# A change to a kernel

A Trainium2 kernel in raw Bass. Each change is traced through the code before it is run; then its result is given, and at the end why.

## The inputs

From the reference program:

~~~python
D_MODEL = 1024
BATCH = 1
SEQ = 256
DEPTH = 2
N_A_LAYERS = DEPTH // 2
N_B_LAYERS = DEPTH - N_A_LAYERS
LRU_WIDTH = D_MODEL
LRU_HEADS = 8
LRU_BLOCK = LRU_WIDTH // LRU_HEADS
CONV_WIDTH = 4
LRU_C = 8.0
ATTN_HEADS = 16
ATTN_HEAD_DIM = 64
ATTN_WIDTH = ATTN_HEADS * ATTN_HEAD_DIM
Q_BLOCK = 128
PEER_HEADS = 8
PEER_NKEYS = 128
PEER_EXPERTS = PEER_NKEYS * PEER_NKEYS
PEER_TOPK = 16
PEER_QDIM = 256
PEER_HALF = PEER_QDIM // 2
PEER_CHUNK = 128
PLE_DIM = 256
EPS = 1e-6
DEPTH_2 = 1
D_ATTN = D_MODEL // 2
HEAD_DIM_A = 64
N_HEADS_A = D_ATTN // HEAD_DIM_A
DILATED_PAIRS = ((128, 1), (512, 4), (2048, 16))
D_REC = D_MODEL - D_ATTN
HGRN_EXPAND = 128
N_HEADS_R = D_REC // HGRN_EXPAND
HEAD_DIM_R = D_REC // N_HEADS_R
HGRN_CHUNK = 32
D_FORGET = N_HEADS_R * HGRN_EXPAND
D_IN = 3 * D_ATTN + 2 * D_FORGET + 2 * D_REC
N_EXPERTS = 32
TOP_K = 4
D_FF = D_MODEL
SWIGLU_LIMIT = 7.0
SWIGLU_ALPHA = 1.702
MOE_BLOCK = 128
_drawn_inputs = setup_inputs
def setup_inputs(seed=0):
    out = dict(first_inputs(seed))
    for name, value in second_inputs(seed + 1).items():
        if name != "x":
            out[name + "_2"] = value
    return out
def setup_inputs(seed=0):
    import zlib
    import numpy as np
    out = dict(_drawn_inputs(seed))
    spreads = {}
    factors = {'a_b_r': 5.425,
     'a_b_i': 5.209,
     'norm_ffn': 2.799,
     'norm_ple': 4.641,
     'hgrn_lb_2': 3.028,
     'hgrn_norm_w_2': 2.674,
     'g_post_ffn_2': 3.97,
     'b_router_2': 2.669,
     'b_gu_2': 8.0,
     'b_down_2': 8.0}
    for name, (base, spread) in spreads.items():
        noise = np.random.default_rng([zlib.crc32(name.encode()), seed]).standard_normal(out[name].shape)
        drawn = base * np.exp(spread * noise) if base else spread * noise
        out[name] = __import__('jax').numpy.asarray(drawn.astype(out[name].dtype))
    for name, factor in factors.items():
        out[name] = (out[name] * factor).astype(out[name].dtype)
    return out
~~~

## The kernel

This version passes the check below. Parts that the changes do not touch are left out, as marked.

~~~python
from contextlib import ExitStack
import numpy as np
import concourse.bass as bass
from concourse import mybir
F32 = mybir.dt.float32
F32R = mybir.dt.float32r
U32 = mybir.dt.uint32
I32 = mybir.dt.int32
ALU = mybir.AluOpType
ACT = mybir.ActivationFunctionType
AX = mybir.AxisListType
P = 128
T = 256
TT = T // P
D = 1024
KC = D // P
EPS = 1e-6
HEADS = 16
PH = 8
NK = 128
TOPK = 16
E2 = 32
DIL_HEADS = 8
REC_HEADS = 4
CHUNK = 32
RING = 2
UNIT = 512
UNITS = 8
PARTS = 3
SLOT = 4096
NEG = -3.0e38
SC = 0.125
STREAM = (
# ... lines 34 to 40 left out
    ("moe", 6, ("D", "D", "D", "DAAA", "A", "A")),
)
BLOCK_TILES = 9
def stream_plan():
    first, ends, engine, nth, unit = {}, [], [], [], {}
    count = {"A": 0, "D": 0, "-": 0}
    for stage, slots, who in STREAM:
        first[stage] = len(ends)
        if stage.startswith(("peer_u", "peer_v")):
            unit[stage] = UNITS * 32 * len(unit)
        for s in range(slots):
            for e in (who[s] if isinstance(who, tuple) else who):
                count[e] += 1
                engine.append(e)
                nth.append(count[e])
            ends.append(len(engine))
    return first, ends, engine, nth, unit
VECS = ("norm_mix0", "norm_mix1", "kv_norm", "norm_ffn0", "norm_ffn1", "norm_ple0", "norm_ple1", "final_norm",
# ... lines 59 to 61 left out
V = {n: i for i, n in enumerate(VECS)}
C_MASK, C_TRI, C_ONES, C_NEG, C_CNT, C_REC, C_RESET = 0, 384, 512, 640, 1024, 1408, 1536
C_IOTA32, C_END = 1792, 1824
def constant_tables():
    k = np.arange(P)[:, None]
    q = np.arange(P)[None, :]
    one = np.ones((P, P), np.float32)
    strict = (k < q).astype(np.float32)
    mask = np.concatenate([strict, one, strict], 1)
    tri = (k > q).astype(np.float32)
    def count(q0, k0):
        d = (q0 + k) - (k0 + q)
        n = ((d >= 0) & (d <= 128)).astype(np.float32)
        n += ((d >= 0) & (d % 4 == 0) & (d <= 512))
        n += ((d >= 0) & (d % 16 == 0) & (d <= 2048))
        return n.astype(np.float32)
    cnt = np.concatenate([count(0, 0), count(128, 0), count(128, 128)], 1)
    neg = np.where(cnt > 0, 0.0, -1e30).astype(np.float32)
    rec = ((k // CHUNK == q // CHUNK) & (k <= q)).astype(np.float32)
    reset = np.tile((np.arange(T) % CHUNK != 0).astype(np.float32), (P, 1))
    iota = np.tile(np.arange(32, dtype=np.float32), (P, 1))
    small = np.concatenate([np.eye(P, dtype=np.float32), np.tile(np.arange(P, dtype=np.float32), (P, 1))], 1)
    late = np.concatenate([mask, tri, one, neg, cnt, rec, reset, iota], 1)
    assert late.shape[1] == C_END
    return small, late
def build(nc, d):
    FIRST, ENDS, TILE_ENGINE, TILE_NTH, FIRST_UNIT = stream_plan()
    SPLIT = {FIRST[k] + s: FIRST_UNIT[k] + UNITS * s for k in FIRST_UNIT for s in range(32)}
    def tile0(stage):
        s = FIRST[stage]
        return ENDS[s - 1] if s else 0
    with ExitStack() as ctx:
        def sb(name, shape, dt=F32):
            return ctx.enter_context(nc.sbuf_tensor(name, shape, dt))
        def sem(name):
            return ctx.enter_context(nc.semaphore(name))
        ring = sb("ring", [P, RING, SLOT])
        big = sb("big", [P, 32768])
        def region(at, *shape):
            n = int(np.prod(shape))
            v = big[:, at:at + n]
            if len(shape) == 2:
                return v.rearrange("p (a b) -> p a b", a=shape[0])
            if len(shape) == 3:
                return v.rearrange("p (a b c) -> p a b c", a=shape[0], b=shape[1])
            return v
# ... lines 108 to 115 left out
        ident = small[:, 0:P]
        iota = small[:, P:2 * P]
# ... lines 118 to 137 left out
        psum = ctx.enter_context(nc.psum_tensor("psum", [P, 8, 512], F32))
        def V8(name):
            return vecs[:, V[name], :]
        hs = region(0, TT, D)
# ... lines 142 to 165 left out
        late = region(12288, C_END)
# ... lines 167 to 200 left out
        bgu = region(4096, 2 * E2, 16)
        bdn = region(5120, D)
        wr = region(6144, KC, E2)
        br = region(6400, E2)
        rank = region(6464, TT, 66)
        G2 = region(6600, TT, 66)
        member = region(6740, TT, E2)
        G = region(6820, TT, E2)
        logit = region(6890, TT, E2)
        gT = region(6960, T)
        tk = region(7220, 64)
        tki = region(7290, 16).bitcast(U32)
        most = region(7310, E2)
        blocks = region(7350, 1).bitcast(I32)
        actT = region(8192, KC, P)
        xgT = region(9216, KC, P)
        S = region(10240, TT, P)
        SG = region(10496, TT, P)
        SGT = region(10752, T)
        Y = region(11008, D)
        xg = region(14336, 2, 2, P)
        sgm = region(14848, 2, 2, P)
        lin = region(15360, 2, 2, P)
        row2 = region(16384, D)
        acc = region(18432, TT, D)
        loaded = [sem(f"half_loaded{i}") for i in range(2 * RING)]
        half_done = sem("half_done")
# ... lines 228 to 232 left out
        tile_done = sem("tile_done")
        act_took = sem("act_took")
        dve_took = sem("dve_took")
# ... lines 236 to 260 left out
        moe_loaded, logits_done, gexp2_in, gexp2_out, g_ready, gT_done, gT_ready, bd_done, act_ready, sig_ready = [
            sem(f"moe_{n}") for n in ("loaded", "logits", "exp_in", "exp_out", "gates", "gates_turned", "gatesT",
                                      "bias_out", "act", "sigmoid")]
        blocks_ready, first_S, gather0_done, gather0_taken, S_ready, moe_done = [sem(f"moe_{n}") for n in (
            "blocks", "first_onehot", "gather0_done", "gather0_taken", "onehot", "done")]
        member_ready, ranks_done = sem("moe_member"), sem("moe_ranks")
# ... lines 267 to 269 left out
        def _(sp):
            sp.dma_start(h[:], d["x"][0].rearrange("(a p) d -> p a d", p=P)).then_inc(x_loaded, 16)
            def half(n, f, src, words=SLOT):
                at = f * words // 2
                sp.dma_start(ring[:, n % RING, at:at + words // 2], src[:, at:at + words // 2]).then_inc(
                    loaded[2 * (n % RING) + f], 16)
            def load(n, src, words=SLOT):
                b = n - RING
                for f in range(2):
                    if b in SPLIT:
                        sp.wait_ge(part_room, SPLIT[b] + UNITS // 2 * (f + 1) + PARTS - 1)
                    elif b >= 0 and f == 0:
                        sp.wait_ge(tile_done, ENDS[b])
                    half(n, f, src, words)
            def plain(stage, w):
                for s in range(w.shape[0]):
                    load(FIRST[stage] + s, w[s])
# ... lines 287 to 313 left out
            n0 = FIRST["moe"]
            w = d["moe"]
            for s in range(RING):
                load(n0 + s, w[0, s])
            sp.wait_ge(blocks_ready, 1)
            n = sp.value_load(blocks[0:1, 0:1], min_val=E2, max_val=2 * E2)
            def turn_of(s, i, src):
                sp.wait_ge(half_done, i * 6 + (s + 7))
                half(n0 + s, 0, src)
                sp.wait_ge(tile_done, i * BLOCK_TILES + ENDS[n0 + s])
                half(n0 + s, 1, src)
            with sp.Fori(0, n - 1) as i:
                for s in range(4):
                    turn_of(s, i, w[i % E2, s + 2])
                for s in range(4, 6):
                    turn_of(s, i, w[(i + 1) % E2, s - 4])
            for s in range(4):
                turn_of(s, n - 1, w[E2 - 1, s + 2])
# ... lines 332 to 335 left out
        def _(pe):
            def slot_in(n, extra=0, halves=(0, 1)):
                for f in halves:
                    pe.wait_ge(loaded[2 * (n % RING) + f], extra + 16 * (n // RING + 1))
                return ring[:, n % RING, :]
# ... lines 341 to 365 left out
            def turn(i, src=hs):
                pe.wait_ge(hs_ready, 2 * (i + 1))
                for b in range(4):
                    for k in range(2):
                        for t in range(TT):
                            c = (2 * b + k) * P
                            mm = pe.transpose(psum[:, 4 + b, k * T + t * P:k * T + (t + 1) * P],
                                              src[:, t, c:c + P], ident)
                    mm.then_inc(turned, 1)
# ... lines 375 to 381 left out
            pe.sem_inc(half_done, 6)
# ... lines 383 to 540 left out
            def spread(i):
                pe.wait_ge(diag_ready, i + 1)
                for k in range(KC):
                    mm = pe.matmul(psum[:, 4 + k // 4, (k % 4) * P:(k % 4 + 1) * P], late[:, C_ONES:C_ONES + P],
                                   diag[:, k, :], start=True, stop=True)
                mm.then_inc(row_done, 1)
# ... lines 547 to 643 left out
            pe.wait_ge(moe_loaded, 80)
# ... lines 645 to 656 left out
            pe.matmul(psum[:, 3, 2 * E2:3 * E2], ones, member[:, 0], start=True, stop=False)
            pe.matmul(psum[:, 3, 2 * E2:3 * E2], ones, member[:, 1], start=False, stop=True).then_inc(ranks_done, 1)
# ... lines 659 to 661 left out
            def gather(bank):
                for k in range(KC):
                    for t in range(TT):
                        mm = pe.matmul(psum[:, bank(k // 4), (k % 4) * P:(k % 4 + 1) * P], hs[:, t, k * P:(k + 1) * P],
                                       S[:, t, :], start=(t == 0), stop=(t == TT - 1))
                    if k % 4 == 3:
                        yield mm
            pe.wait_ge(first_S, 1)
            for mm in gather(lambda b: 5 + b):
                mm.then_inc(gather0_done, 1)
            pe.wait_ge(gather0_taken, 2)
# ... lines 673 to 676 left out
            def scatter(stop):
                for t in range(TT):
                    for c in range(2):
                        mm = pe.matmul(psum[:, 4 + 2 * t + c, :], SGT[:, t * P:(t + 1) * P], Y[:, c * 512:(c + 1) * 512],
                                       start=False, stop=stop, skip_group_check=True)
                return mm
            n0, m0 = FIRST["moe"], tile0("moe")
            n = pe.value_load(blocks[0:1, 0:1], min_val=E2, max_val=2 * E2)
            with pe.Fori(0, n) as i:
                def free(m):
                    j = m - m0
                    if j < 3:
                        pe.wait_ge(act_took, i * 5 + (TILE_NTH[m + 6] - 5))
                    elif TILE_ENGINE[m - 3] == "A":
                        pe.wait_ge(act_took, i * 5 + TILE_NTH[m - 3])
                    else:
                        pe.wait_ge(dve_took, i * 4 + TILE_NTH[m - 3])
                for s in range(4):
                    free(m0 + s)
                    for f in range(4):
                        if f % 2 == 0:
                            w = slot_in(n0 + s, i * 48, (f // 2,)).rearrange("p (g k f) -> p g k f", g=4, k=KC)
                        for k in range(KC):
                            mm = pe.matmul(psum[:, (m0 + s) % 3, f * P:(f + 1) * P], w[:, f, k, :],
                                           xgT[:, k, :], start=(k == 0), stop=(k == KC - 1))
                        if f == 1:
                            mm.then_inc(half_done, 1)
                    mm.then_inc(tile_done, 1)
                    if s == 0:
                        pe.wait_ge(act_took, i * 5 + (TILE_NTH[m0 + 8] - 5))
                        scatter(False)
                pe.wait_ge(S_ready, i + 1)
                free(m0 + 4)
                for t in range(TT):
                    mm = pe.transpose(psum[:, (m0 + 4) % 3, t * P:(t + 1) * P], SG[:, t, :], ident)
                mm.then_inc(tile_done, 1)
                free(m0 + 5)
                free(m0 + 6)
                for mm in gather(lambda b: (m0 + 5 + b) % 3):
                    mm.then_inc(tile_done, 1)
                pe.wait_ge(act_ready, i * 4 + 4)
                for s in range(4, 6):
                    m = m0 + 3 + s
                    free(m)
                    for k in range(KC):
                        if k % 4 == 0:
                            w = slot_in(n0 + s, i * 48, (k // 4,)).rearrange("p (k f) -> p k f", k=KC)
                        mm = pe.matmul(psum[:, m % 3, :], actT[:, k, :], w[:, k, :], start=(k == 0), stop=(k == KC - 1))
                        if k == 3:
                            mm.then_inc(half_done, 1)
                    mm.then_inc(tile_done, 1)
            pe.wait_ge(act_took, n * 5 + (TILE_NTH[m0 + 8] - 5))
# ... lines 729 to 731 left out
        def _(act):
            act.dma_start(small[:], d["small"]).then_inc(small_loaded, 16)
            act.dma_start(vecs[:], d["vecs"]).then_inc(small_loaded, 16)
            def tile_in(m, plus=0):
                act.wait_ge(tile_done, plus + (m + 1))
                return psum[:, m % 3, :]
            def root(i):
                act.wait_ge(var_ready, i + 1)
                act.activation(std[:], ms[:], ACT.Sqrt).then_inc(std_ready, 1)
            def two(x):
                return x.rearrange("p (a b) -> p a b", a=2)
# ... lines 743 to 916 left out
            for b in range(2):
                act.wait_ge(gather0_done, b + 1)
                act.activation(xgT[:, 4 * b:4 * b + 4, :], psum[:, 5 + b, :].rearrange("p (a b) -> p a b", a=4),
                               ACT.Copy).then_inc(gather0_taken, 1)
            m = tile0("moe")
            act.wait_ge(blocks_ready, 1)
            n = act.value_load(blocks[0:1, 0:1], min_val=E2, max_val=2 * E2)
            with act.Fori(0, n) as i:
                for s in range(4):
                    act.wait_ge(dve_took, i * 4 + TILE_NTH[m + s])
                    act.activation(sgm[:, s % 2], xg[:, s % 2], ACT.Sigmoid, scale=1.702).then_inc(sig_ready, 1)
                act.activation(SGT, tile_in(m + 4, i * BLOCK_TILES)[:, 0:T], ACT.Copy).then_inc(act_took, 1)
                for b in range(2):
                    act.activation(xgT[:, 4 * b:4 * b + 4, :],
                                   tile_in(m + 5 + b, i * BLOCK_TILES).rearrange("p (a b) -> p a b", a=4),
                                   ACT.Copy).then_inc(act_took, 1)
                for c in range(2):
                    act.activation(Y[:, c * 512:(c + 1) * 512], tile_in(m + 7 + c, i * BLOCK_TILES),
                                   ACT.Copy).then_inc(act_took, 1)
            root(10)
        @block.vector
        def _(dve):
            def tile_in(m, plus=0):
                dve.wait_ge(tile_done, plus + (m + 1))
                return psum[:, m % 3, :]
            def two(x):
                return x.rearrange("p (a b) -> p a b", a=2)
            def wide(v, n):
                return v.unsqueeze(2).to_broadcast([P, v.shape[1], n])
# ... lines 946 to 1248 left out
            def spread(i, vec, row=row):
                for k in range(KC):
                    j = dve.tensor_scalar(diag[:, k, :], ident, vec[:, k:k + 1], None, ALU.mult)
                j.then_inc(diag_ready, 1)
                dve.wait_ge(row_done, i + 1)
                dve.tensor_copy(row.rearrange("p (a b) -> p a b", a=2), psum[:, 4:6, :])
                dve.drain()
# ... lines 1256 to 1389 left out
            m = tile0("mix_out")
# ... lines 1391 to 1441 left out
            dve.drain()
# ... lines 1443 to 1455 left out
            dve.memset(rank[:, :, 2 * E2:66], -1.0)
            dve.memset(G2[:, :, 2 * E2:66], 0.0)
            for t in range(TT):
                dve.scalar_tensor_tensor(rank[:, t, 0:E2], ranks[:, t, :], 1.0, member[:, t, :], ALU.add, ALU.mult)
                dve.tensor_copy(G2[:, t, 0:E2], G[:, t, :])
                dve.tensor_copy(G2[:, t, E2:2 * E2], G[:, t, :])
            dve.tensor_reduce(most[:, 0:1], psum[:, 3, 2 * E2:3 * E2], AX.X, ALU.max)
            dve.drain()
            for t in range(TT):
                dve.tensor_scalar(rank[:, t, 0:E2], rank[:, t, 0:E2], -1.0, None, ALU.add)
            dve.tensor_scalar(most[:, 1:2], most[:, 0:1], P + 0.5, float(E2), ALU.is_gt, ALU.mult)
            dve.drain()
            for t in range(TT):
                dve.tensor_scalar(rank[:, t, E2:2 * E2], rank[:, t, 0:E2], -float(P), None, ALU.add)
            dve.tensor_scalar(most[:, 2:3], most[:, 1:2], float(E2), None, ALU.add)
            dve.drain()
            dve.tensor_copy(blocks, most[:, 2:3])
            for t in range(TT):
                dve.tensor_scalar(S[:, t, :], iota, rank[:, t, 0:1], None, ALU.is_equal)
            dve.wait_ge(gT_done, 1)
            dve.tensor_copy(gT[0:E2, :], psum[0:E2, 4, 0:T])
            dve.drain().then_inc(first_S, 1)
            dve.drain().then_inc(blocks_ready, 1)
            m = tile0("moe")
            rflat, gflat = (v.rearrange("p a b -> p (a b)") for v in (rank, G2))
            bflat = bgu.rearrange("p a b -> p (a b)")
            n = dve.value_load(blocks[0:1, 0:1], min_val=E2, max_val=2 * E2)
            with dve.Fori(0, n) as i:
                for s in range(4):
                    x = tile_in(m + s, i * BLOCK_TILES)
                    for f in range(2):
                        dve.tensor_scalar(xg[:, s % 2, f, :], x[:, f * P:(f + 1) * P],
                                          bflat[:, bass.ds(i * 16 + (2 * s + f), 1)], 7.0, ALU.add, ALU.min)
                    for f in range(2):
                        j = dve.tensor_scalar(lin[:, s % 2, f, :], x[:, (2 + f) * P:(3 + f) * P],
                                              bflat[:, bass.ds(i * 16 + (8 + 2 * s + f), 1)], 7.0, ALU.add, ALU.min)
                    j.then_inc(dve_took, 1)
                    dve.drain()
                    if s == 0:
                        for t in range(TT):
                            dve.tensor_scalar(S[:, t, :], iota, rflat[:, bass.ds(i + (t * 66 + 1), 1)], None, ALU.is_equal)
                            dve.tensor_scalar(SG[:, t, :], iota, rflat[:, bass.ds(i + t * 66, 1)],
                                              gflat[:, bass.ds(i + t * 66, 1)], ALU.is_equal, ALU.mult)
                        dve.drain().then_inc(S_ready, 1)
                    dve.tensor_scalar(lin[:, s % 2], lin[:, s % 2], -7.0, 1.0, ALU.max, ALU.add)
                    dve.drain()
                    dve.tensor_tensor(lin[:, s % 2], lin[:, s % 2], xg[:, s % 2], ALU.mult)
                    dve.drain()
                    dve.wait_ge(sig_ready, i * 4 + (s + 1))
                    dve.tensor_tensor(actT[:, 2 * s:2 * s + 2, :], lin[:, s % 2], sgm[:, s % 2], ALU.mult).then_inc(act_ready, 1)
# ... lines 1506 to 1513 left out
        def _(pool):
# ... lines 1515 to 1520 left out
            def lows(stage, start, end):
                n0, u0 = FIRST[stage], FIRST_UNIT[stage]
                rounds = (end - start) // 48
                with pool.Fori(0, rounds) as it:
                    for j in range(start, start + 48):
                        low(u0 + j, n0 + j // UNITS, j % UNITS, it)
                for j in range(start + 48 * rounds, end):
                    low(u0 + j, n0 + j // UNITS, j % UNITS)
# ... lines 1529 to 1532 left out
                def distances(b, at):
                    pool.tensor_tensor(away[:, b], iota.unsqueeze(1).to_broadcast([P, 4, P]),
                                       scratch[:, bass.ds(at, 4)].unsqueeze(2).to_broadcast([P, 4, P]),
                                       ALU.subtract).then_inc(away_ready, 1)
# ... lines 1537 to 1544 left out
            for i in range(2):
                pool.dma_start(bgu[:, i * E2:(i + 1) * E2], d["bgu"]).then_inc(moe_loaded, 16)
# ... lines 1547 to 1549 left out
def _columns(w, width=512):
    k, n = w.shape
    return np.ascontiguousarray(
        w.reshape(k // P, P, n // width, width).transpose(2, 1, 0, 3)).reshape(n // width, P, k // P * width)
def _vec(v):
    return v.reshape(-1, 8, P).transpose(2, 0, 1)
def kernel(**inputs):
# ... lines 1557 to 1587 left out
    moe = np.empty((E2, 6, P, SLOT), np.float32)
    moe[:, 0:4] = a["w_gu_2"][0].reshape(E2, KC, P, 2, 4, 2, P).transpose(0, 4, 2, 3, 5, 1, 6).reshape(E2, 4, P, SLOT)
    moe[:, 4:6] = a["w_down_2"][0].reshape(E2, KC, P, 2, 512).transpose(0, 3, 2, 1, 4).reshape(E2, 2, P, SLOT)
    out["moe"] = moe
    out["bgu"] = np.ascontiguousarray(a["b_gu_2"][0].reshape(E2, 16, P).transpose(2, 0, 1))
# ... lines 1593 to 1596 left out
    d = {k: nc.dram_tensor(f"in_{k}", v.shape, F32, kind="ExternalInput").ap() for k, v in out.items()}
    d["out"] = nc.dram_tensor("out_0", (1, T, D), F32, kind="ExternalOutput").ap()
# ... lines 1599 to 1602 left out
~~~

## The check

Each version is built for the chip and then run in the instruction-level simulator with its race detector on. The run must end, and the outputs must be finite and agree with the reference within bounds. A version can fail by a data race, a semaphore race, a deadlock, NaN or inf, wrong values, a read of memory that it has not written, or a refusal by the build. The simulator fills memory that was never written with NaN and refuses most reads of bytes that still belong to an earlier tile. The race detector takes semaphore waits and drains, with what follows from them, as order. Queue order serves between TensorE's matmuls and transposes, except in the row-tile case below; on another engine it does not order a compute instruction's write after an earlier compute instruction's read, whatever the distance. It also counts as data races, when nothing orders them, two engines on one PSUM bank and 32-partition quadrant, reads included; two matmuls from different row tiles of one tiling mode into one bank and quadrant; and two Pool instructions in which different Q7 cores both read or both write the same 16 partitions, the cores being counted from each operand's start partition. A wait on an engine's compute instruction covers its earlier compute instructions. Most reads of SBUF or PSUM bytes last written under another tensor's name are refused, padding included.

## Change 1, to the kernel above

~~~diff
--- before.py
+++ after.py
@@ -38,9 +38,10 @@
     ("peer_q1", 4, "AA"), ("peer_keys1", 1, "A" * 8), ("peer_u1", 32, "AA"), ("peer_v1", 32, "--"),
     ("ple_gate1", 2, "AA"), ("ple_proj1", 1, "DDDD"),
     ("ada", 12, "D"), ("mix_in", 7, ("AA", "AA", "AA", "DD", "AA", "AA", "DD")), ("mix_out", 2, "DD"),
-    ("moe", 6, ("D", "D", "D", "DAAA", "A", "A")),
 )
-BLOCK_TILES = 9
+CAP = 64
+BLOCKS = E2 + T * 4 // CAP
+HALVES = 12
 def stream_plan():
     first, ends, engine, nth, unit = {}, [], [], [], {}
     count = {"A": 0, "D": 0, "-": 0}
@@ -61,7 +62,7 @@
         "ada0", "ada1", "ada2", "ada3", "ada4", "ada5")
 V = {n: i for i, n in enumerate(VECS)}
 C_MASK, C_TRI, C_ONES, C_NEG, C_CNT, C_REC, C_RESET = 0, 384, 512, 640, 1024, 1408, 1536
-C_IOTA32, C_END = 1792, 1824
+C_IOTA32, C_ECOL, C_END = 1792, 1824, 1832
 def constant_tables():
     k = np.arange(P)[:, None]
     q = np.arange(P)[None, :]
@@ -81,7 +82,8 @@
     reset = np.tile((np.arange(T) % CHUNK != 0).astype(np.float32), (P, 1))
     iota = np.tile(np.arange(32, dtype=np.float32), (P, 1))
     small = np.concatenate([np.eye(P, dtype=np.float32), np.tile(np.arange(P, dtype=np.float32), (P, 1))], 1)
-    late = np.concatenate([mask, tri, one, neg, cnt, rec, reset, iota], 1)
+    ecol = np.tile(np.arange(P, dtype=np.float32)[:, None], (1, 8))
+    late = np.concatenate([mask, tri, one, neg, cnt, rec, reset, iota, ecol], 1)
     assert late.shape[1] == C_END
     return small, late
 def build(nc, d):
@@ -198,33 +200,43 @@
         blast = region(31744, 4, 8)
         decay = region(31776, 4, 8)
         ysb = region(18432, TT, D)
-        bgu = region(4096, 2 * E2, 16)
-        bdn = region(5120, D)
-        wr = region(6144, KC, E2)
-        br = region(6400, E2)
-        rank = region(6464, TT, 66)
-        G2 = region(6600, TT, 66)
-        member = region(6740, TT, E2)
-        G = region(6820, TT, E2)
-        logit = region(6890, TT, E2)
-        gT = region(6960, T)
-        tk = region(7220, 64)
-        tki = region(7290, 16).bitcast(U32)
-        most = region(7310, E2)
-        blocks = region(7350, 1).bitcast(I32)
-        actT = region(8192, KC, P)
-        xgT = region(9216, KC, P)
-        S = region(10240, TT, P)
-        SG = region(10496, TT, P)
-        SGT = region(10752, T)
-        Y = region(11008, D)
-        xg = region(14336, 2, 2, P)
-        sgm = region(14848, 2, 2, P)
-        lin = region(15360, 2, 2, P)
+        wring = [ring[:, r // 2, (r % 2) * 2048:(r % 2 + 1) * 2048] for r in range(4)] + [
+            region(at, 2048) for at in (22528, 24576, 26624, 28672, 30720, 4096, 6144, 8192)]
+        bdn = region(10240, D)
+        wr = region(11264, KC, E2)
+        br = region(11520, E2)
+        rank = region(11552, TT, E2)
+        member = region(11616, TT, E2)
+        G = region(11680, TT, E2)
+        logit = region(11744, TT, E2)
+        tk = region(11808, 64)
+        tki = region(11872, 16).bitcast(U32)
+        nb = region(11888, BLOCKS)
+        nth = region(11936, BLOCKS)
+        rs = region(11984, BLOCKS)
+        sel = region(12032, BLOCKS)
+        rankB = region(12080, TT, BLOCKS)
+        blocks = region(12176, 1).bitcast(I32)
+        cell = region(12177, 1).bitcast(I32)
+        experts_of = region(12184, 64).bitcast(I32)
+        S = region(14144, TT, CAP)
+        E = region(14272, CAP)
+        bgu = region(14336, 2 * D)
         row2 = region(16384, D)
-        acc = region(18432, TT, D)
+        Y = region(16384, 512)
+        SGT = region(16896, T)
+        SG = region(17152, TT, 2, CAP)
+        xgT = region(17408, KC, CAP)
+        actT = region(17920, 4, P)
+        g1 = region(18432, 512)
+        sig = region(18944, 512)
+        lin = region(19456, 512)
+        act_sb = region(19968, 512)
+        rankT = region(20480, T)
+        gT = region(20736, T)
+        GB = region(20992, TT, BLOCKS)
+        acc = region(22528, TT, D)
         loaded = [sem(f"half_loaded{i}") for i in range(2 * RING)]
-        half_done = sem("half_done")
         hi_ready = sem("hi_ready")
         lo_ready, pool_lo_ready = sem("lo_ready"), sem("pool_lo_ready")
         part_room = sem("part_room")
@@ -261,8 +273,15 @@
         moe_loaded, logits_done, gexp2_in, gexp2_out, g_ready, gT_done, gT_ready, bd_done, act_ready, sig_ready = [
             sem(f"moe_{n}") for n in ("loaded", "logits", "exp_in", "exp_out", "gates", "gates_turned", "gatesT",
                                       "bias_out", "act", "sigmoid")]
-        blocks_ready, first_S, gather0_done, gather0_taken, S_ready, moe_done = [sem(f"moe_{n}") for n in (
-            "blocks", "first_onehot", "gather0_done", "gather0_taken", "onehot", "done")]
+        w_loaded = [sem(f"moe_w{i}") for i in range(HALVES)]
+        w_free, cell_ready, cell_seen, cell_taken, first_ready = [sem(f"moe_{n}") for n in (
+            "w_free", "expert_ready", "expert_seen", "expert_taken", "first_onehot")]
+        nb_ready, start_done, sel_ready, table_done, bgu_zero = [sem(f"moe_{n}") for n in (
+            "nblocks", "starts", "selection", "table", "bias_zero")]
+        gate_up_done, gate_taken, gather_done, x_taken, S_ready, SG_ready, E_ready = [sem(f"moe_{n}") for n in (
+            "gate_up", "gate_taken", "gather_done", "x_taken", "onehot", "gates_onehot", "bias_onehot")]
+        turn_done, actT_taken, actT_taken2, sgt_done, sgt_taken, out_taken, moe_done = [sem(f"moe_{n}") for n in (
+            "act_turned", "act_taken", "act_taken2", "sg_turned", "sg_taken", "out_taken", "done")]
         member_ready, ranks_done = sem("moe_member"), sem("moe_ranks")
         y_ready, out_stored = sem("y_ready"), sem("out_stored")
         block = ctx.enter_context(nc.Block())
@@ -311,24 +330,24 @@
             plain("ada", d["ada"])
             plain("mix_in", d["mix_in"])
             plain("mix_out", d["mix_out"])
-            n0 = FIRST["moe"]
             w = d["moe"]
-            for s in range(RING):
-                load(n0 + s, w[0, s])
-            sp.wait_ge(blocks_ready, 1)
-            n = sp.value_load(blocks[0:1, 0:1], min_val=E2, max_val=2 * E2)
-            def turn_of(s, i, src):
-                sp.wait_ge(half_done, i * 6 + (s + 7))
-                half(n0 + s, 0, src)
-                sp.wait_ge(tile_done, i * BLOCK_TILES + ENDS[n0 + s])
-                half(n0 + s, 1, src)
+            sp.wait_ge(tile_done, ENDS[FIRST["mix_out"]])
+            for r in range(2):
+                sp.dma_start(wring[r], w[0, r]).then_inc(w_loaded[r], 16)
+            sp.wait_ge(tile_done, ENDS[FIRST["mix_out"] + 1])
+            for r in range(2, HALVES):
+                sp.dma_start(wring[r], w[0, r]).then_inc(w_loaded[r], 16)
+            sp.wait_ge(cell_ready, 1)
+            n = sp.value_load(blocks[0:1, 0:1], min_val=E2, max_val=BLOCKS - 1)
             with sp.Fori(0, n - 1) as i:
-                for s in range(4):
-                    turn_of(s, i, w[i % E2, s + 2])
-                for s in range(4, 6):
-                    turn_of(s, i, w[(i + 1) % E2, s - 4])
-            for s in range(4):
-                turn_of(s, n - 1, w[E2 - 1, s + 2])
+                sp.wait_ge(cell_ready, i + 1)
+                sp.sem_inc(cell_seen, 1)
+                e = sp.value_load(cell[0:1, 0:1], min_val=0, max_val=E2 - 1)
+                sp.drain().then_inc(cell_taken, 1)
+                for r in range(HALVES):
+                    sp.wait_ge(w_free, i * HALVES + (r + 1))
+                    sp.dma_start(wring[r], w[e, r]).then_inc(w_loaded[r], 16)
+            sp.sem_inc(cell_taken, 2)
             sp.wait_ge(y_ready, TT)
             sp.dma_start(d["out"][0].rearrange("(a p) d -> p a d", p=P), hs).then_inc(out_stored, 16)
             sp.wait_ge(out_stored, 16)
@@ -379,7 +398,6 @@
                     pe.wait_ge(lo_ready, (0 if it is None else it * 32) + (j + 1 - (j + 1) // 3))
                 return whi[:, j % PARTS, :], wlo[:, j % PARTS, :]
             pe.sem_inc(part_room, 2)
-            pe.sem_inc(half_done, 6)
             pe.wait_ge(small_loaded, 32)
             turn(0)
             pe.wait_ge(xT_ready, 4)
@@ -641,7 +659,7 @@
             spread(2)
             spread(3)
             pe.wait_ge(xT_ready, 40)
-            pe.wait_ge(moe_loaded, 80)
+            pe.wait_ge(moe_loaded, 64)
             for t in range(TT):
                 for k in range(KC):
                     pe.matmul(psum[:, 3, t * E2:(t + 1) * E2], xT[:, k, t * P:(t + 1) * P], wr[:, k, :],
@@ -654,78 +672,89 @@
             pe.matmul(psum[:, 3, 0:E2], strict, member[:, 0], start=True, stop=True)
             pe.matmul(psum[:, 3, E2:2 * E2], ones, member[:, 0], start=True, stop=False)
             pe.matmul(psum[:, 3, E2:2 * E2], strict, member[:, 1], start=False, stop=True)
-            pe.matmul(psum[:, 3, 2 * E2:3 * E2], ones, member[:, 0], start=True, stop=False)
-            pe.matmul(psum[:, 3, 2 * E2:3 * E2], ones, member[:, 1], start=False, stop=True).then_inc(ranks_done, 1)
+            for t in range(TT):
+                mm = pe.matmul(psum[0:E2, 5, 0:BLOCKS], member[:, t], ones[:, 0:BLOCKS], start=(t == 0), stop=(t == 1))
+            mm.then_inc(ranks_done, 1)
             for t in range(TT):
                 mm = pe.transpose(psum[0:E2, 4, t * P:(t + 1) * P], G[:, t, :], ident)
             mm.then_inc(gT_done, 1)
-            def gather(bank):
+            pe.wait_ge(nb_ready, 1)
+            for t in range(TT):
+                pe.transpose(psum[0:E2, 6, t * P:(t + 1) * P], rank[:, t, :], ident)
+            pe.matmul(psum[0:E2, 5, 64:64 + BLOCKS], strict[0:E2, 0:E2], nb[0:E2, :], start=True, stop=True)
+            pe.matmul(psum[0:1, 5, 128:129], ones[0:E2, 0:1], nb[0:E2, 0:1], start=True, stop=True).then_inc(start_done, 1)
+            pe.wait_ge(sel_ready, 1)
+            for t in range(TT):
+                o = psum[:, 7, t * BLOCKS:(t + 1) * BLOCKS]
+                pe.matmul(o, rankT[0:E2, t * P:(t + 1) * P], sel[0:E2, :], start=True, stop=False)
+                pe.matmul(o, ones[0:E2, :], rs[0:E2, :], start=False, stop=True)
+                pe.matmul(psum[:, 7, (2 + t) * BLOCKS:(3 + t) * BLOCKS], gT[0:E2, t * P:(t + 1) * P], sel[0:E2, :],
+                          start=True, stop=True)
+            pe.matmul(psum[0:1, 7, 4 * BLOCKS:5 * BLOCKS], late[0:E2, C_ECOL:C_ECOL + 1], sel[0:E2, :],
+                      start=True, stop=True).then_inc(table_done, 1)
+            def gather():
                 for k in range(KC):
                     for t in range(TT):
-                        mm = pe.matmul(psum[:, bank(k // 4), (k % 4) * P:(k % 4 + 1) * P], hs[:, t, k * P:(k + 1) * P],
+                        mm = pe.matmul(psum[:, 2, k * CAP:(k + 1) * CAP], hs[:, t, k * P:(k + 1) * P],
                                        S[:, t, :], start=(t == 0), stop=(t == TT - 1))
-                    if k % 4 == 3:
-                        yield mm
-            pe.wait_ge(first_S, 1)
-            for mm in gather(lambda b: 5 + b):
-                mm.then_inc(gather0_done, 1)
-            pe.wait_ge(gather0_taken, 2)
+                mm.then_inc(gather_done, 1)
+            def scatter(stop):
+                for t in range(TT):
+                    for c in range(2):
+                        r = slice(CAP * c, CAP * (c + 1))
+                        mm = pe.matmul(psum[:, 4 + 2 * t + c, :], SGT[r, t * P:(t + 1) * P], Y[r, :],
+                                       start=False, stop=stop, skip_group_check=True)
+                return mm
+            pe.wait_ge(first_ready, 1)
+            gather()
             for t in range(TT):
                 for c in range(2):
                     pe.matmul(psum[:, 4 + 2 * t + c, :], gT[0:E2, t * P:(t + 1) * P],
                               bdn[0:E2, c * 512:(c + 1) * 512], start=True, stop=False, skip_group_check=True)
-            def scatter(stop):
+            n = pe.value_load(blocks[0:1, 0:1], min_val=E2, max_val=BLOCKS - 1)
+            with pe.Fori(0, n) as i:
+                pe.wait_ge(E_ready, i + 1)
+                pe.wait_ge(x_taken, i + 1)
+                pe.wait_ge(sgt_taken, i + 1)
+                for b in range(2):
+                    for c in range(2):
+                        pe.matmul(psum[CAP * c:CAP * (c + 1), b, :], E, bgu[:, (2 * b + c) * 512:(2 * b + c + 1) * 512],
+                                  start=True, stop=False, skip_group_check=True)
+                for k in range(KC):
+                    pe.wait_ge(w_loaded[k], i * 16 + 16)
+                    for b in range(2):
+                        for c in range(2):
+                            mm = pe.matmul(psum[CAP * c:CAP * (c + 1), b, :], xgT[:, k, :],
+                                           wring[k][:, (2 * b + c) * 512:(2 * b + c + 1) * 512],
+                                           start=False, stop=(k == KC - 1), skip_group_check=True)
+                        if b == 0 and k == KC - 1:
+                            mm.then_inc(gate_up_done, 1)
+                    mm.then_inc(w_free, 1)
+                pe.wait_ge(out_taken, i + 1)
+                scatter(False)
+                pe.wait_ge(S_ready, i + 1)
+                gather()
+                pe.wait_ge(act_ready, i + 1)
+                for c in range(4):
+                    mm = pe.transpose(psum[:, 3 - 3 * (c // 2), (c % 2) * P:(c % 2 + 1) * P], act_sb[:, c * P:(c + 1) * P], ident)
+                    if c % 2:
+                        mm.then_inc(turn_done, 1)
+                pe.wait_ge(SG_ready, i + 1)
                 for t in range(TT):
-                    for c in range(2):
-                        mm = pe.matmul(psum[:, 4 + 2 * t + c, :], SGT[:, t * P:(t + 1) * P], Y[:, c * 512:(c + 1) * 512],
-                                       start=False, stop=stop, skip_group_check=True)
-                return mm
-            n0, m0 = FIRST["moe"], tile0("moe")
-            n = pe.value_load(blocks[0:1, 0:1], min_val=E2, max_val=2 * E2)
-            with pe.Fori(0, n) as i:
-                def free(m):
-                    j = m - m0
-                    if j < 3:
-                        pe.wait_ge(act_took, i * 5 + (TILE_NTH[m + 6] - 5))
-                    elif TILE_ENGINE[m - 3] == "A":
-                        pe.wait_ge(act_took, i * 5 + TILE_NTH[m - 3])
-                    else:
-                        pe.wait_ge(dve_took, i * 4 + TILE_NTH[m - 3])
-                for s in range(4):
-                    free(m0 + s)
-                    for f in range(4):
-                        if f % 2 == 0:
-                            w = slot_in(n0 + s, i * 48, (f // 2,)).rearrange("p (g k f) -> p g k f", g=4, k=KC)
-                        for k in range(KC):
-                            mm = pe.matmul(psum[:, (m0 + s) % 3, f * P:(f + 1) * P], w[:, f, k, :],
-                                           xgT[:, k, :], start=(k == 0), stop=(k == KC - 1))
-                        if f == 1:
-                            mm.then_inc(half_done, 1)
-                    mm.then_inc(tile_done, 1)
-                    if s == 0:
-                        pe.wait_ge(act_took, i * 5 + (TILE_NTH[m0 + 8] - 5))
-                        scatter(False)
-                pe.wait_ge(S_ready, i + 1)
-                free(m0 + 4)
-                for t in range(TT):
-                    mm = pe.transpose(psum[:, (m0 + 4) % 3, t * P:(t + 1) * P], SG[:, t, :], ident)
-                mm.then_inc(tile_done, 1)
-                free(m0 + 5)
-                free(m0 + 6)
-                for mm in gather(lambda b: (m0 + 5 + b) % 3):
-                    mm.then_inc(tile_done, 1)
-                pe.wait_ge(act_ready, i * 4 + 4)
-                for s in range(4, 6):
-                    m = m0 + 3 + s
-                    free(m)
-                    for k in range(KC):
-                        if k % 4 == 0:
-                            w = slot_in(n0 + s, i * 48, (k // 4,)).rearrange("p (k f) -> p k f", k=KC)
-                        mm = pe.matmul(psum[:, m % 3, :], actT[:, k, :], w[:, k, :], start=(k == 0), stop=(k == KC - 1))
-                        if k == 3:
-                            mm.then_inc(half_done, 1)
-                    mm.then_inc(tile_done, 1)
-            pe.wait_ge(act_took, n * 5 + (TILE_NTH[m0 + 8] - 5))
+                    mm = pe.transpose(psum[:, 1, t * P:(t + 1) * P], SG[:, t].rearrange("p a b -> p (a b)"), ident)
+                mm.then_inc(sgt_done, 1)
+                pe.wait_ge(x_taken, i + 2)
+                for j in range(4):
+                    pe.wait_ge(w_loaded[8 + j], i * 16 + 16)
+                    if j % 2 == 0:
+                        pe.wait_ge(actT_taken2 if j else actT_taken, i + 1)
+                    for f in range(2):
+                        for c in range(2):
+                            mm = pe.matmul(psum[CAP * c:CAP * (c + 1), 2, :], actT[:, j, f * CAP:(f + 1) * CAP],
+                                           wring[8 + j][:, (2 * f + c) * 512:(2 * f + c + 1) * 512],
+                                           start=(j + f == 0), stop=(j + f == 4), skip_group_check=True)
+                    mm.then_inc(w_free, 1)
+            pe.wait_ge(out_taken, n + 1)
             scatter(True).then_inc(moe_done, 1)
             spread(4)
         @block.scalar
@@ -914,25 +943,24 @@
             root(9)
             act.wait_ge(gexp2_in, 1)
             act.activation(tk[:, 16:32], tk[:, 16:32], ACT.Exp).then_inc(gexp2_out, 1)
-            for b in range(2):
-                act.wait_ge(gather0_done, b + 1)
-                act.activation(xgT[:, 4 * b:4 * b + 4, :], psum[:, 5 + b, :].rearrange("p (a b) -> p a b", a=4),
-                               ACT.Copy).then_inc(gather0_taken, 1)
-            m = tile0("moe")
-            act.wait_ge(blocks_ready, 1)
-            n = act.value_load(blocks[0:1, 0:1], min_val=E2, max_val=2 * E2)
+            act.sem_inc(out_taken, 1)
+            act.sem_inc(sgt_taken, 1)
+            act.wait_ge(gather_done, 1)
+            act.activation(xgT, psum[:, 2, :].rearrange("p (a b) -> p a b", a=KC), ACT.Copy).then_inc(x_taken, 1)
+            act.wait_ge(cell_ready, 1)
+            n = act.value_load(blocks[0:1, 0:1], min_val=E2, max_val=BLOCKS - 1)
             with act.Fori(0, n) as i:
-                for s in range(4):
-                    act.wait_ge(dve_took, i * 4 + TILE_NTH[m + s])
-                    act.activation(sgm[:, s % 2], xg[:, s % 2], ACT.Sigmoid, scale=1.702).then_inc(sig_ready, 1)
-                act.activation(SGT, tile_in(m + 4, i * BLOCK_TILES)[:, 0:T], ACT.Copy).then_inc(act_took, 1)
-                for b in range(2):
-                    act.activation(xgT[:, 4 * b:4 * b + 4, :],
-                                   tile_in(m + 5 + b, i * BLOCK_TILES).rearrange("p (a b) -> p a b", a=4),
-                                   ACT.Copy).then_inc(act_took, 1)
-                for c in range(2):
-                    act.activation(Y[:, c * 512:(c + 1) * 512], tile_in(m + 7 + c, i * BLOCK_TILES),
-                                   ACT.Copy).then_inc(act_took, 1)
+                act.wait_ge(gate_taken, i + 1)
+                act.activation(sig, g1, ACT.Sigmoid, scale=1.702).then_inc(sig_ready, 1)
+                act.wait_ge(gather_done, i + 2)
+                act.activation(xgT, psum[:, 2, :].rearrange("p (a b) -> p a b", a=KC), ACT.Copy).then_inc(x_taken, 1)
+                act.wait_ge(turn_done, i * 2 + 1)
+                act.activation(actT[:, 0:2, :], psum[:, 3, 0:256].rearrange("p (a b) -> p a b", a=2),
+                               ACT.Copy).then_inc(actT_taken, 1)
+                act.wait_ge(sgt_done, i + 1)
+                act.activation(SGT, psum[:, 1, 0:T], ACT.Copy).then_inc(sgt_taken, 1)
+                act.wait_ge(w_free, i * HALVES + HALVES)
+                act.activation(Y, psum[:, 2, :], ACT.Copy).then_inc(out_taken, 1)
             root(10)
         @block.vector
         def _(dve):
@@ -1439,6 +1467,8 @@
             dve.memset(member, 0.0)
             dve.memset(Y, 0.0)
             dve.memset(SGT, 0.0)
+            dve.memset(sel, 0.0)
+            dve.memset(region(12184, 64), 0.0)
             dve.drain()
             i32 = late[:, C_IOTA32:C_IOTA32 + E2]
             for k in range(4):
@@ -1453,56 +1483,69 @@
             dve.drain().then_inc(member_ready, 1)
             dve.wait_ge(ranks_done, 1)
             ranks = psum[:, 3, 0:2 * E2].rearrange("p (a b) -> p a b", a=2)
-            dve.memset(rank[:, :, 2 * E2:66], -1.0)
-            dve.memset(G2[:, :, 2 * E2:66], 0.0)
-            for t in range(TT):
-                dve.scalar_tensor_tensor(rank[:, t, 0:E2], ranks[:, t, :], 1.0, member[:, t, :], ALU.add, ALU.mult)
-                dve.tensor_copy(G2[:, t, 0:E2], G[:, t, :])
-                dve.tensor_copy(G2[:, t, E2:2 * E2], G[:, t, :])
-            dve.tensor_reduce(most[:, 0:1], psum[:, 3, 2 * E2:3 * E2], AX.X, ALU.max)
-            dve.drain()
-            for t in range(TT):
-                dve.tensor_scalar(rank[:, t, 0:E2], rank[:, t, 0:E2], -1.0, None, ALU.add)
-            dve.tensor_scalar(most[:, 1:2], most[:, 0:1], P + 0.5, float(E2), ALU.is_gt, ALU.mult)
-            dve.drain()
-            for t in range(TT):
-                dve.tensor_scalar(rank[:, t, E2:2 * E2], rank[:, t, 0:E2], -float(P), None, ALU.add)
-            dve.tensor_scalar(most[:, 2:3], most[:, 1:2], float(E2), None, ALU.add)
-            dve.drain()
-            dve.tensor_copy(blocks, most[:, 2:3])
-            for t in range(TT):
-                dve.tensor_scalar(S[:, t, :], iota, rank[:, t, 0:1], None, ALU.is_equal)
+            counts = psum[0:E2, 5, 0:BLOCKS]
+            for t in range(TT):
+                dve.scalar_tensor_tensor(rank[:, t, :], ranks[:, t, :], 1000.0, member[:, t, :], ALU.add, ALU.mult)
+            dve.tensor_scalar(nb[0:E2, :], counts, CAP + 0.5, 1.0, ALU.is_gt, ALU.add)
+            dve.drain()
+            for t in range(TT):
+                dve.tensor_scalar(rank[:, t, :], rank[:, t, :], -1000.0, None, ALU.add)
+            for k in range(2, T // CAP):
+                dve.scalar_tensor_tensor(nb[0:E2, :], counts, CAP * k + 0.5, nb[0:E2, :], ALU.is_gt, ALU.add)
+                dve.drain()
+            dve.drain().then_inc(nb_ready, 1)
             dve.wait_ge(gT_done, 1)
             dve.tensor_copy(gT[0:E2, :], psum[0:E2, 4, 0:T])
-            dve.drain().then_inc(first_S, 1)
-            dve.drain().then_inc(blocks_ready, 1)
-            m = tile0("moe")
-            rflat, gflat = (v.rearrange("p a b -> p (a b)") for v in (rank, G2))
-            bflat = bgu.rearrange("p a b -> p (a b)")
-            n = dve.value_load(blocks[0:1, 0:1], min_val=E2, max_val=2 * E2)
+            dve.wait_ge(start_done, 1)
+            dve.tensor_tensor(nth[0:E2, :], iota[0:E2, 0:BLOCKS], psum[0:E2, 5, 64:64 + BLOCKS], ALU.subtract)
+            dve.tensor_copy(rankT[0:E2, :], psum[0:E2, 6, 0:T])
+            dve.tensor_copy(blocks[0:1, :], psum[0:1, 5, 128:129])
+            dve.drain()
+            dve.tensor_tensor(rs[0:E2, :], nth[0:E2, :], nb[0:E2, :], ALU.is_lt)
+            dve.drain()
+            dve.scalar_tensor_tensor(sel[0:E2, :], nth[0:E2, :], -0.5, rs[0:E2, :], ALU.is_gt, ALU.mult)
+            dve.drain()
+            dve.scalar_tensor_tensor(rs[0:E2, :], sel[0:E2, :], -float(CAP), nth[0:E2, :], ALU.mult, ALU.mult)
+            dve.drain().then_inc(sel_ready, 1)
+            dve.tensor_copy(E, sel[:, 0:1].to_broadcast([P, CAP])).then_inc(E_ready, 1)
+            dve.wait_ge(table_done, 1)
+            dve.tensor_copy(rankB, psum[:, 7, 0:2 * BLOCKS].rearrange("p (a b) -> p a b", a=2))
+            dve.tensor_copy(GB, psum[:, 7, 2 * BLOCKS:4 * BLOCKS].rearrange("p (a b) -> p a b", a=2))
+            dve.tensor_copy(experts_of[0:1, 0:BLOCKS], psum[0:1, 7, 4 * BLOCKS:5 * BLOCKS])
+            dve.drain()
+            dve.tensor_copy(cell[0:1, :], experts_of[0:1, 1:2])
+            for t in range(TT):
+                dve.tensor_scalar(S[:, t, :], iota[:, 0:CAP], rankB[:, t, 0:1], None, ALU.is_equal)
+            dve.drain().then_inc(first_ready, 1)
+            dve.drain().then_inc(cell_ready, 1)
+            rflat, gflat = (v.rearrange("p a b -> p (a b)") for v in (rankB, GB))
+            n = dve.value_load(blocks[0:1, 0:1], min_val=E2, max_val=BLOCKS - 1)
             with dve.Fori(0, n) as i:
-                for s in range(4):
-                    x = tile_in(m + s, i * BLOCK_TILES)
-                    for f in range(2):
-                        dve.tensor_scalar(xg[:, s % 2, f, :], x[:, f * P:(f + 1) * P],
-                                          bflat[:, bass.ds(i * 16 + (2 * s + f), 1)], 7.0, ALU.add, ALU.min)
-                    for f in range(2):
-                        j = dve.tensor_scalar(lin[:, s % 2, f, :], x[:, (2 + f) * P:(3 + f) * P],
-                                              bflat[:, bass.ds(i * 16 + (8 + 2 * s + f), 1)], 7.0, ALU.add, ALU.min)
-                    j.then_inc(dve_took, 1)
-                    dve.drain()
-                    if s == 0:
-                        for t in range(TT):
-                            dve.tensor_scalar(S[:, t, :], iota, rflat[:, bass.ds(i + (t * 66 + 1), 1)], None, ALU.is_equal)
-                            dve.tensor_scalar(SG[:, t, :], iota, rflat[:, bass.ds(i + t * 66, 1)],
-                                              gflat[:, bass.ds(i + t * 66, 1)], ALU.is_equal, ALU.mult)
-                        dve.drain().then_inc(S_ready, 1)
-                    dve.tensor_scalar(lin[:, s % 2], lin[:, s % 2], -7.0, 1.0, ALU.max, ALU.add)
-                    dve.drain()
-                    dve.tensor_tensor(lin[:, s % 2], lin[:, s % 2], xg[:, s % 2], ALU.mult)
-                    dve.drain()
-                    dve.wait_ge(sig_ready, i * 4 + (s + 1))
-                    dve.tensor_tensor(actT[:, 2 * s:2 * s + 2, :], lin[:, s % 2], sgm[:, s % 2], ALU.mult).then_inc(act_ready, 1)
+                dve.wait_ge(gather_done, i + 1)
+                for t in range(TT):
+                    j = dve.tensor_scalar(S[:, t, :], iota[:, 0:CAP], rflat[:, bass.ds(i + (t * BLOCKS + 1), 1)], None,
+                                          ALU.is_equal)
+                j.then_inc(S_ready, 1)
+                dve.wait_ge(sgt_taken, i + 1)
+                for t in range(TT):
+                    j = dve.tensor_scalar(SG[:, t], iota[:, 0:CAP].unsqueeze(1).to_broadcast([P, 2, CAP]),
+                                          rflat[:, bass.ds(i + t * BLOCKS, 1)], gflat[:, bass.ds(i + t * BLOCKS, 1)],
+                                          ALU.is_equal, ALU.mult)
+                j.then_inc(SG_ready, 1)
+                dve.wait_ge(gate_up_done, i + 1)
+                dve.tensor_scalar(g1, psum[:, 0, :], 7.0, None, ALU.min).then_inc(gate_taken, 1)
+                dve.wait_ge(w_free, i * HALVES + KC)
+                dve.tensor_scalar(lin, psum[:, 1, :], 7.0, -7.0, ALU.min, ALU.max)
+                dve.drain()
+                dve.scalar_tensor_tensor(lin, lin, 1.0, g1, ALU.add, ALU.mult)
+                dve.drain()
+                dve.wait_ge(sig_ready, i + 1)
+                dve.tensor_tensor(act_sb, lin, sig, ALU.mult).then_inc(act_ready, 1)
+                dve.tensor_copy(E, sel[:, bass.ds(i + 1, 1)].to_broadcast([P, CAP])).then_inc(E_ready, 1)
+                dve.wait_ge(turn_done, i * 2 + 2)
+                dve.tensor_copy(actT[:, 2:4, :], psum[:, 0, 0:256].rearrange("p (a b) -> p a b", a=2)).then_inc(actT_taken2, 1)
+                dve.wait_ge(cell_taken, i + 1)
+                dve.tensor_copy(cell[0:1, :], experts_of[0:1, bass.ds(i + 2, 1)]).then_inc(cell_ready, 1)
             dve.wait_ge(moe_done, 1)
             for t in range(TT):
                 dve.tensor_copy(acc[:, t, :].rearrange("p (a b) -> p a b", a=2), psum[:, 4 + 2 * t:6 + 2 * t, :])
@@ -1542,8 +1585,9 @@
                         distances(b, it * 8 + (4 * b + 8))
                 lows(f"peer_v{l}", PARTS - 1, 256)
             pool.wait_ge(hs_ready, 18)
-            for i in range(2):
-                pool.dma_start(bgu[:, i * E2:(i + 1) * E2], d["bgu"]).then_inc(moe_loaded, 16)
+            pool.memset(bgu, 0.0).then_inc(bgu_zero, 1)
+            pool.wait_ge(bgu_zero, 1)
+            pool.dma_start(bgu[0:E2, :], d["bgu"]).then_inc(moe_loaded, 16)
             pool.dma_start(bdn[0:E2, :], d["bdn"]).then_inc(moe_loaded, 16)
             pool.dma_start(wr, d["wr"]).then_inc(moe_loaded, 16)
             pool.dma_start(br[0:1, :], d["br"]).then_inc(moe_loaded, 16)
@@ -1585,11 +1629,11 @@
     out["ada"] = _columns(a["w_ada_2"][0])
     out["mix_in"] = _columns(a["w_in_2"][0])
     out["mix_out"] = _columns(a["w_out_2"][0])
-    moe = np.empty((E2, 6, P, SLOT), np.float32)
-    moe[:, 0:4] = a["w_gu_2"][0].reshape(E2, KC, P, 2, 4, 2, P).transpose(0, 4, 2, 3, 5, 1, 6).reshape(E2, 4, P, SLOT)
-    moe[:, 4:6] = a["w_down_2"][0].reshape(E2, KC, P, 2, 512).transpose(0, 3, 2, 1, 4).reshape(E2, 2, P, SLOT)
+    moe = np.empty((E2, HALVES, P, 2048), np.float32)
+    moe[:, 0:8] = a["w_gu_2"][0].reshape(E2, KC, P, 2048)
+    moe[:, 8:12] = a["w_down_2"][0].reshape(E2, 2, 4, P, D).transpose(0, 2, 3, 1, 4).reshape(E2, 4, P, 2048)
     out["moe"] = moe
-    out["bgu"] = np.ascontiguousarray(a["b_gu_2"][0].reshape(E2, 16, P).transpose(2, 0, 1))
+    out["bgu"] = a["b_gu_2"][0]
     out["bdn"] = a["b_down_2"][0]
     out["wr"] = np.ascontiguousarray(a["w_router_2"][0].reshape(KC, P, E2).transpose(1, 0, 2))
     out["br"] = a["b_router_2"]
~~~

### Trace

1. The diff, hunk by hunk.
 - STREAM loses its `moe` row. `CAP = 64`, `BLOCKS = 32 + 1024//64 = 48` and `HALVES = 12` are added.
 - `late` gains 8 columns (`C_ECOL`), so `C_END` is 1832.
 - The MoE regions are laid out again, with 12 `wring` buffers and `acc` at 22528.
 - Semaphores: per-half `w_loaded`, then `w_free`, the `cell_*` set, and the turn, gather and taken counters.
 - SP prefetches 12 halves, then reloads by an expert number read from `cell`.
 - PE builds a block table in banks 5, 6 and 7, then runs a loop over banks 0 to 3 with the sum in 4 to 7.
 - ACT and DVE loops are rewritten; Pool clears `bgu` before a 32-row load.
 - The host repacks `moe` and `bgu`.

2. Space. `bdn` 10240–11264, `wr` to 11520, `br` to 11552, `rank`, `member`, `G`, `logit` to 11808, `tk` to 11872, `tki` to 11888. `nb`, `nth`, `rs`, `sel` lie at 11888–12080, and `rankB` ends at 12176. `blocks` is 12176, `cell` 12177, `experts_of` 12184–12248. `late` is 12288–14120, `S` 14144–14272, `E` to 14336, `bgu` to 16384. `Y`, `SGT`, `SG` fill 16384–17408; `xgT` ends at 17920 and `actT` at 18432. Simultaneously live MoE regions are disjoint. `row2` shares with `Y`, `SGT` and `SG`; the row2 readers before `dve.memset(Y, 0.0)` are in left-out lines.

3. Do early SP writes hit live data? `wring[0:2]` use ring slot 0 after `tile_done >= ENDS[FIRST["mix_out"]]`, which needs `mix_out` to start on an even slot. The start of STREAM is left out. Halves 2 to 11 wait for both `mix_out` slots. The other tenants of 4096–10240 and 22528–32768 at that time are in left-out region lines, so no printed conflict exists.

4. Block counts. `nb = 1 + (count > 64.5)`, then k = 2, 3 add at 128.5 and 192.5. A count of 256 gives 4. The total is at most (1024 + 32·63)/64 = 47.5, so 47, equal to `max_val=BLOCKS - 1`. With no surplus it is 32, equal to `min_val`. Both bounds hold.

5. Table values. `rank = (r + 1000)*member - 1000` gives r for members and -1000 otherwise. `strict[0:E2, 0:E2]` sums earlier experts' blocks; `nth` is column minus start; `sel` is 1 where 0 <= nth < nb. `rs = -64*sel*nth`, and the matmul pair gives rank - 64·nth. For an expert with count 70, r = 69 in its second block gives slot 5, and r = 5 gives -59, which matches nothing. Columns at or past n have rank 0 and gate 0; S from such a column is built in the last trip, but its gathered rows feed no block. Each update of `nb`, `rs` and `sel` has a drain before its next reader.

6. Table banks. PE writes bank 5 again only after `nb_ready`, which follows the `counts` reads. DVE reads bank 4 while PE works in 5 and 6. Bank 7 is read after `table_done`, and the bias writes there follow `first_ready`, whose drain follows the reads. Every start group in bank 7 is closed before the next opens, so clearing bits costs no partial sum.

7. Cell protocol. Initially `cell = experts_of[1]`, `cell_ready` = 1. SP trip 0 loads block 1's weights and raises `cell_taken` to 1; DVE trip 0 then writes entry 2 and raises `cell_ready` to 2. SP makes n-1 trips, then adds 2, so `cell_taken` = n+1. DVE's last trip needs n. Its last index is n+1 <= 48, inside the 64 cleared words. No cycle and no out-of-bounds access.

8. Weight ring. PE raises `w_free` 12 times a trip, in order r = 0..11. SP trip i waits `i*12 + r + 1`, so half r was consumed in trip i. Each half has its own semaphore, with one DMA at a time and a PE wait of 16(i+1). Block n-1 is the last one loaded. The shared-count hazard the Trainium skill describes in DMA: Bandwidth & Descriptors does not arise.

9. Main loop, trip 0. `E_ready`=1, `x_taken`=1 and `sgt_taken`=1 (from `sem_inc`) let PE in. Bank 0 holds gates and bank 1 linears, with c choosing partitions 0–63 or 64–127. Bias starts each half bank and the k loop accumulates. DVE reads bank 0 after `gate_up_done`, when PE's remaining writes of the k loop go to bank 1, and bank 1 after `w_free >= 8`. `scatter(False)` multiplies zeros by zeros, and `gather` fills bank 2. Transposes go to banks 3 and 0 after `act_ready`; SG goes to bank 1. The down product enters bank 2 after `x_taken >= 2`; start is j+f=0 and stop is 4, reached only at j=3, f=1.

10. Middle trip, i = 5. Bank 0's last reader (the `actT` upper copy) was waited through `actT_taken2 >= 5`; bank 1's through `sgt_taken >= 6`; bank 3's through `actT_taken >= 5`; bank 2's through `out_taken >= 6` before `gather`. No engine reads a bank being written.

11. Do same-engine overwrites on DVE lack order? `lin` is overwritten after the product that reads it, but `act_ready`, PE's transposes and `turn_done >= 2i+2` lie between. `g1` is followed by a drain, and ACT's read by `sig_ready`. `E` waits behind `gate_up_done`, `S` behind `gather_done`, `SG` behind `sgt_taken`, `act_sb` behind `turn_done`, `cell` behind `cell_taken`. On ACT, `Y` is rewritten after `w_free`, later than the scatter that read it.

12. Do scatter's K=64 row tiles collide? c=0 uses rows 0–63 and banks 4 and 6; c=1 uses rows 64–127 and banks 5 and 7. The two tiles never share a bank. The earlier K=32 bias writes to banks 5 and 7 are another tiling mode, with full-array matmuls between them and the first scatter. The Trainium skill (PSUM) reports the collision for row tiles of one tiling mode.

13. Layouts. `actT[:, j, f*64:]` is feature 512f + 128j + p; the packed down weight is [j, p, f, d] at column (2f+c)*512, a match. Gate/up columns (2b+c)*512 give halves c of part b. `SG` repeats the slots twice, so `SGT[64c:]` pairs with `Y[64c:]`, the output columns 512c onward. The activation clamps as before.

14. Small items. Pool clears all of `bgu`, waits, then loads 32 rows, so `E`'s zero rows meet zeros. Four DMAs make 64, the new PE wait. Vector operations take at most one PSUM input. `late` matches `C_END`: 1824 + 8. The final `scatter(True)` waits `out_taken >= n+1`, after ACT's last SGT copy; `acc` over `wring[4]` is written after `moe_done`.

15. Weighing. No printed line yields a fault. The riskiest access is SP's early write of twelve halves over `big` and the ring; it is closed by the two `tile_done` waits as far as shown, with slot parity and hidden tenants as the remaining doubt. The forecast is a pass.

Verdict before the run: it passes the check (chance of passing: 73 in 100).

### Result

The version passed the check. It also gave the right result on a Trainium2 chip.

## Why change 1 passed

A near version failed with a data race:

~~~text
PsumBankConflict: PSUM bank conflict (core 0): Activation READ(psum) and the earlier PE WRITE(psum) both use PSUM bank 3, partitions 0-31, and nothing orders them: the earlier instruction is PE instruction #11400 and engine Activation is only synchronized with PE instructions through #11398.
Prior Instruction I-6175 :  PE Matmult out=[dt.float32@psum_set+1920:[[4096, 128], [1, 128]]] in=[dt.float32@small_set:[[256, 128], [1, 128]], dt.float32@big_set+20352:[[32768, 128], [1, 128]]] start_tensor_calc=True stop_tensor_calc=True is_transpose=True tile_size=(128, 128) tile_position=(0, 0)  update:S[moe_act_turned]++1
[cut]
~~~

From that version to this one (the hunks that bear on the fault; 3 others are left out):

~~~diff
--- before.py
+++ after.py
@@ -736,5 +737,5 @@
                 pe.wait_ge(act_ready, i + 1)
                 for c in range(4):
-                    mm = pe.transpose(psum[:, 3, c * P:(c + 1) * P], act_sb[:, c * P:(c + 1) * P], ident)
+                    mm = pe.transpose(psum[:, 3 - 3 * (c // 2), (c % 2) * P:(c % 2 + 1) * P], act_sb[:, c * P:(c + 1) * P], ident)
                     if c % 2:
                         mm.then_inc(turn_done, 1)
@@ -1542,5 +1544,5 @@
                 dve.tensor_copy(E, sel[:, bass.ds(i + 1, 1)].to_broadcast([P, CAP])).then_inc(E_ready, 1)
                 dve.wait_ge(turn_done, i * 2 + 2)
-                dve.tensor_copy(actT[:, 2:4, :], psum[:, 3, 256:512].rearrange("p (a b) -> p a b", a=2)).then_inc(actT_taken2, 1)
+                dve.tensor_copy(actT[:, 2:4, :], psum[:, 0, 0:256].rearrange("p (a b) -> p a b", a=2)).then_inc(actT_taken2, 1)
                 dve.wait_ge(cell_taken, i + 1)
                 dve.tensor_copy(cell[0:1, :], experts_of[0:1, bass.ds(i + 2, 1)]).then_inc(cell_ready, 1)
~~~

The easiest place to break is the turning of `act_sb` in four 128-column pieces. PE raises `turn_done` after pieces 1 and 3, and ACT reads the first pair from bank 3 after `i * 2 + 1`, while PE may still transpose the second pair.

What keeps it right is the destination `psum[:, 3 - 3 * (c // 2), ...]`: pieces 0 and 1 go to bank 3, pieces 2 and 3 to bank 0. PE enters bank 0 after `act_ready`, which follows DVE's `g1` read. DVE takes bank 0 after `i * 2 + 2`, and PE waits `actT_taken2` before the next trip's bias writes.

The near version wrote all four pieces to bank 3. Its message names PE #11400, output offset 1920 = 3·512 + 384, input offset 20352 = 19968 + 384: piece 3. ACT was ordered only through #11398, which fits piece 1. The ACT instruction is not printed; it is likely the `actT[:, 0:2, :]` copy.

The deciding rule is in the check's text and on the skill's PSUM page: two engines on one bank and quadrant collide even at different columns. That page reports a hardware error and wrong data on trn2. The near version on a chip: not run.

The trace in hindsight. The forecast was right. Steps 9 and 10 decided it: they place the transposes in banks 3 and 0 and check each bank's last reader. They never spell out the overlap that broke the near version, ACT reading bank 3 while PE writes pieces 2 and 3. Step 15 put the greatest risk elsewhere, in the prefetch. Step 11's `SG` wait behind `sgt_taken` was rightly found.

Two steps are wrong in a detail. Step 12 calls the matmuls between the K=32 bias writes and the first scatter full-array; they use all 128 rows but only 64 columns, since `E` and `xgT[:, k, :]` are `CAP` wide. Its finding that the two scatter row tiles never share a bank stands. Step 3 puts the other tenants of 22528–32768 in left-out lines, but the diff prints `blast` and `decay` at 31744–31808, inside `wring[8]`; only their uses are left out.

Steps 2 and 3 rested on left-out lines: the `row2` readers, the start of STREAM and other tenants of `big`. The passing run settles these doubts for the checked schedule. `cell_seen` was not examined by name; nothing printed waits on it.

To carry over. When one engine signals part of a PSUM result so that another can read it early, check that the producer's following writes go to another bank or quadrant, or are ordered after that read, since different columns of the same bank still collide when nothing orders them.
